# A change to a kernel

A Trainium2 kernel in raw Bass for eight cores. Each change is traced through the code before it is run; then its result is given, and at the end why.

## The inputs

From the reference program:

~~~python
D_MODEL = 1024
BATCH = 8
SEQ = 2048
DEPTH = 1
DA_HEADS = 4
DA_HEAD_DIM = 64
DA_V_DIM = 2 * DA_HEAD_DIM
RET_HEADS = 4
RET_QK_DIM = 64
RET_V_DIM = 128
RET_CHUNK = 128
Q_BLOCK = 128
D_FF = 2816
ROPE_THETA = 10000.0
EPS = 1e-6
N_MOD = 9
DA_QK_W = DA_HEADS * 2 * DA_HEAD_DIM
DA_V_W = DA_HEADS * DA_V_DIM
RET_QK_W = RET_HEADS * RET_QK_DIM
RET_V_W = RET_HEADS * RET_V_DIM
IN_SPLITS = (DA_QK_W, DA_QK_W, DA_V_W, RET_QK_W, RET_QK_W, RET_V_W, RET_V_W, D_MODEL, D_MODEL)
IN_WIDTH = 2 * DA_QK_W + DA_V_W + 2 * RET_QK_W + 2 * RET_V_W + 2 * D_MODEL
def setup_inputs(seed: int = 0) -> dict:
    key = jax.random.key(seed)
    ks = jax.random.split(key, 32)
    f32 = jnp.float32
    L = DEPTH
    D = D_MODEL
    def nrm(k, shape, scale):
        return jax.random.normal(k, shape, f32) * scale
    def gain(k, shape):
        return 1.0 + 0.05 * jax.random.normal(k, shape, f32)
    base_logit = jnp.log(2.0 ** (5.0 + jnp.arange(RET_HEADS, dtype=f32)) - 1.0)
    offset = jax.random.randint(ks[2], (BATCH, 1), 0, 1024, dtype=jnp.int32)
    positions = jnp.arange(SEQ, dtype=jnp.int32)[None, :] + offset
    return {
        'x': nrm(ks[0], (BATCH, SEQ, D), 1.0),
        'c': nrm(ks[1], (BATCH, D), 1.0),
        'positions': positions,
        'w_ada': nrm(ks[3], (L, D, N_MOD * D), D ** -0.5),
        'b_ada': nrm(ks[4], (L, N_MOD * D), 0.02),
        'norm_ffn1': gain(ks[5], (L, D)),
        'ffn1_w1': nrm(ks[6], (L, D, D_FF), D ** -0.5),
        'ffn1_w3': nrm(ks[7], (L, D, D_FF), D ** -0.5),
        'ffn1_w2': nrm(ks[8], (L, D_FF, D), D_FF ** -0.5),
        'norm_mix': gain(ks[9], (L, D)),
        'w_in': nrm(ks[10], (L, D, IN_WIDTH), D ** -0.5),
        'b_merge': nrm(ks[11], (L, 2, D), 0.02),
        'da_q_gain': gain(ks[12], (L, DA_HEAD_DIM)),
        'da_k_gain': gain(ks[13], (L, DA_HEAD_DIM)),
        'da_lambda_q1': nrm(ks[14], (L, DA_HEAD_DIM), 0.1),
        'da_lambda_k1': nrm(ks[15], (L, DA_HEAD_DIM), 0.1),
        'da_lambda_q2': nrm(ks[16], (L, DA_HEAD_DIM), 0.1),
        'da_lambda_k2': nrm(ks[17], (L, DA_HEAD_DIM), 0.1),
        'da_subln': gain(ks[18], (L, DA_V_DIM)),
        'ret_decay_f': base_logit[None] + nrm(ks[19], (L, RET_HEADS), 0.1),
        'ret_decay_b': base_logit[None] + nrm(ks[20], (L, RET_HEADS), 0.1),
        'ret_norm': gain(ks[21], (L, RET_V_DIM)),
        'w_branch_a': nrm(ks[22], (L, DA_V_W, D), DA_V_W ** -0.5),
        'w_branch_r': nrm(ks[23], (L, RET_V_W, D), RET_V_W ** -0.5),
        'w_out': nrm(ks[24], (L, D, D), D ** -0.5),
        'norm_ffn2': gain(ks[25], (L, D)),
        'ffn2_w1': nrm(ks[26], (L, D, D_FF), D ** -0.5),
        'ffn2_w3': nrm(ks[27], (L, D, D_FF), D ** -0.5),
        'ffn2_w2': nrm(ks[28], (L, D_FF, D), D_FF ** -0.5),
    }
~~~

## The kernel

This version passes the check below. Parts that the changes do not touch are left out, as marked.

~~~python
import math
import numpy as np
import concourse.bass as bass
import concourse.mybir as mybir
from concourse.bass_utils import run_bass_kernel_spmd
F32 = mybir.dt.float32
BF16 = mybir.dt.bfloat16
I32 = mybir.dt.int32
AF = mybir.ActivationFunctionType
ALU = mybir.AluOpType
AX = mybir.AxisListType
D = 1024
S = 2048
NB = 8
DFF = 2816
NCH = D // 128
# ... lines 17 to 28 left out
        self.sem = nc.alloc_semaphore(name)
# ... lines 30 to 32 left out
    def up(self, key=None, by=1):
        self.n += by
        self.now[key] = self.n
        return by
    def at(self, key):
        return 1 if self.known is None else self.known[key]
def write_program(nc, table):
    sigs = {}
    def sig(name):
        sigs[name] = Sig(nc, name, table)
        return sigs[name]
# ... lines 44 to 50 left out
    bada_d = din("b_adaT", [128, 72])
    gains_d = din("gainsT", [128, 3 * NCH])
# ... lines 53 to 57 left out
    ones_d = din("ones", [128, 128])
    blk_d = din("blk", [128, 128]); rmat_d = din("rmat", [128, 128])
    inv_d = din("inv", [128, 2])
    etab_d = din("etab", [128, 128]); diag2_d = din("diag2", [128, 128]); xe_d = din("xe", [128, 256])
    jv_d = din("jv", [128, 2])
    gqk_d = din("gqk", [128, 2]); lqk_d = din("lqk", [128, 256])
    gsub_d = din("gsubT", [128, 1]); gret_d = din("gretT", [128, 1])
    dec_d = din("dec", [128, 12]); bm_d = din("bmT", [128, 16])
    wba_d = din("w_ba", [NCH * 128, 512]); wbr_d = din("w_br", [NCH * 128, 512])
    wout_d = din("w_out", [4 * 128, 2048])
    arena = nc.alloc_sbuf_tensor('arena', [128, 207 * 256], F32)
    pp = [nc.alloc_psum_tensor('pp%d' % i, [128, 1024], F32) for i in range(4)]
    def view(off, dtype, shape, parts=128):
        n = math.prod(shape)
        es = DSIZE[dtype]
        assert off % 4 == 0 and off + n * es <= 207 * 1024, (off, shape)
        ap = arena.bitcast(dtype)[0:parts, off // es: off // es + n]
        if len(shape) == 2:
            ap = ap.rearrange("p (a b) -> p a b", a=shape[0])
        elif len(shape) == 3:
            ap = ap.rearrange("p (a b c) -> p a b c", a=shape[0], b=shape[1])
        elif len(shape) == 4:
            ap = ap.rearrange("p (a b c d) -> p a b c d", a=shape[0], b=shape[1], c=shape[2])
        return ap
    def ps(i, a=0, b=512):
        return pp[i // 2][:, (i % 2) * 512 + a:(i % 2) * 512 + b]
    def ps_bf4(i):
        base = (i % 2) * 1024
        return pp[i // 2].bitcast(BF16)[:, base:base + 512]
    def chunk(n):
        return slice(n * 128, (n + 1) * 128)
    K = 1024
    OFF_CONST = 64 * K
    OFF_FREE = 70 * K
    XT = view(0, F32, [NCH, S])
    at = [OFF_CONST]
    def const(dtype, shape):
        v = view(at[0], dtype, shape)
        at[0] += math.prod(shape) * DSIZE[dtype]
        return v
    ONESF = const(F32, [128]); IDB = const(BF16, [128])
    MOD = const(F32, [72]); BADA = const(F32, [72]); GAINS = const(F32, [24])
    CT = const(F32, [NCH]); SC = const(F32, [NCH])
    NA = const(F32, [24]); HG = const(F32, [24]); EPSC = const(F32, [1])
    BLKF = const(F32, [128]); RMB = const(BF16, [128]); INV = const(F32, [2])
    GQK = const(F32, [2]); GSUB = const(F32, [1]); GRC = const(F32, [1]); DEC = const(F32, [12])
    BM = const(F32, [16]); LGN = const(F32, [12]); LG = const(F32, [12])
    ET = const(F32, [128]); DG = const(F32, [128]); XE = const(F32, [2, 128]); JV = const(F32, [2])
    GAM = const(F32, [4]); ZET = const(F32, [8])
    NLAM = const(F32, [1]); LTMP = const(F32, [8])
    SSR = const(F32, [2, 4]); RSR = const(F32, [2, 4])
    assert at[0] <= OFF_FREE
# ... lines 110 to 115 stand in the diff
    HTG = view(OFF_FREE, BF16, [NCH, 1024])
    GT = view(OFF_FREE + 16 * K, BF16, [NFC, 1024])
    W1s = [view(OFF_FREE + 60 * K + i * 8 * K, BF16, [NCH, 256]) for i in range(3)]
    W3s = [view(OFF_FREE + 60 * K + i * 8 * K + 4 * K, BF16, [NCH, 256]) for i in range(3)]
    W2s = [view(OFF_FREE + 84 * K + i * 11 * K, BF16, [NFC, 256]) for i in range(2)]
    O_SCR = OFF_FREE + 106 * K
    SL = [view(O_SCR + i * 2 * K, F32, [512]) for i in range(2)]
    FSQ = [view(O_SCR + 4 * K + i * 2 * K, F32, [512]) for i in range(2)]
    FRS = [view(O_SCR + 8 * K + i * 2 * K, F32, [512]) for i in range(2)]
    FTM = [view(O_SCR + 12 * K + i * 2 * K, F32, [512]) for i in range(2)]
    FSQM = [view(OFF_FREE + 132 * K + i * 2 * K, F32, [512]) for i in range(2)]
    FSTM = view(OFF_FREE + 106 * K, F32, [512])
    FTMM = [view(OFF_FREE + 110 * K + i * 2 * K, F32, [512]) for i in range(2)]
    LQK = view(OFF_FREE + 134 * K, F32, [256]); PRD = view(OFF_FREE + 135 * K, F32, [128])
    POSI = view(OFF_FREE + 126 * K, I32, [512]); POSF = view(OFF_FREE + 122 * K, F32, [512])
    KI = view(OFF_FREE + 126 * K, I32, [512]); WM = view(OFF_FREE + 126 * K, F32, [512])
    KF = view(OFF_FREE + 128 * K, F32, [512])
    COSC = [view(OFF_FREE + o * K, F32, [512]) for o in (124, 120)]
    SINC = [view(OFF_FREE + o * K, F32, [512]) for o in (130, 108)]
    HTH = [view(OFF_FREE + i * 16 * K, BF16, [NCH, 1024]) for i in range(2)]
    KT = view(OFF_FREE + 32 * K, BF16, [2, S])
    VA = view(OFF_FREE + 40 * K, BF16, [NT, 2, 130])
    PT = view(OFF_FREE + 48 * K + 512, BF16, [3, 2, 512])
    WS = [view(OFF_FREE + o * K, BF16, [NCH, 256]) for o in (76, 80, 56)]
    COS = view(OFF_FREE + 60 * K, F32, [S]); SIN = view(OFF_FREE + 68 * K, F32, [S])
    OAT = view(OFF_FREE + 84 * K, BF16, [4, S])
    QT = view(OFF_FREE + 100 * K, BF16, [2, S])
    ZSb = [view(OFF_FREE + (122 + i * 2) * K, F32, [512]) for i in range(2)]
    ZRb = [view(OFF_FREE + (126 + i * 2) * K, F32, [512]) for i in range(2)]
    ZCb = [view(OFF_FREE + (130 + i * 2) * K, F32, [512]) for i in range(2)]
    ZNb = view(OFF_FREE + 134 * K, BF16, [2, 512])
    ZDb = [view(OFF_FREE + (49 + i * 2) * K, F32, [512]) for i in range(2)]
    O_EP = OFF_FREE + 110 * K
    ACS = view(O_EP, F32, [8, 129])
    T1e = view(O_EP + 4 * K + 256, F32, [4, 128]); Oe = view(O_EP + 6 * K + 256, F32, [4, 128])
    ONe = view(O_EP + 8 * K + 256, BF16, [4, 128])
    RC = view(O_EP + 9 * K + 256, F32, [4, 2]); RL = view(O_EP + 9 * K + 288, F32, [4])
    RSE = view(O_EP + 9 * K + 320, F32, [4])
    RQT = view(OFF_FREE + 100 * K, BF16, [2, S]); RKT = view(OFF_FREE + 108 * K, BF16, [2, S])
    YT = view(OFF_FREE + 100 * K, BF16, [4, S])
    VR = view(OFF_FREE + 32 * K, BF16, [NT, 512]); SG = view(OFF_FREE + 116 * K, BF16, [NT, 512])
    RB = view(OFF_FREE + 60 * K, BF16, [NT, 4, 128])
    MK = view(OFF_FREE + 48 * K, F32, [2, 2, 128]); XI = view(OFF_FREE + 50 * K, F32, [2, 2, 128])
    ST = [view(OFF_FREE + (52 + 2 * i) * K, F32, [4, 128]) for i in range(2)]
    JR = view(OFF_FREE + 52 * K, F32, [4, 128]); YG = view(OFF_FREE + 54 * K, BF16, [2, 4, 128])
    KZ = view(OFF_FREE + 132 * K, BF16, [2, 8, 64]); PR = view(OFF_FREE + 132 * K, BF16, [2, 2, 256])
    QX = [view(OFF_FREE + (56 + 2 * i) * K, BF16, [2, 2, 2, 128]) for i in range(2)]
    MG = [view(OFF_FREE + o * K, BF16, [S]) for o in (32, 36, 40, 44, 48, 124, 128, 132)]
    O_MW = [OFF_FREE + o * K for o in (76, 60)]
    MWA = [view(o, BF16, [NCH, 128]) for o in O_MW]
    MWR = [view(o + 2 * K, BF16, [NCH, 128]) for o in O_MW]
    MBA = [view(o + 4 * K, BF16, [4, 128]) for o in O_MW]
    MBR = [view(o + 5 * K, BF16, [4, 128]) for o in O_MW]
    SA = [view(OFF_FREE + (116 + i * 2) * K, F32, [512]) for i in range(2)]
    SR = [view(OFF_FREE + (120 + i * 2) * K, F32, [512]) for i in range(2)]
    WO = [view(OFF_FREE + o * K, BF16, [NCH, 256]) for o in (52, 56, 66, 70)]
    def ht(k, g):
# ... lines 173 to 179 stand in the diff
    XL = [[sig('x_loaded%d_%d' % (h, c)) for c in range(NCH)] for h in range(2)]
    W13L = [sig('w13_loaded%d' % i) for i in range(3)]
    W2L = [sig('w2_loaded%d' % i) for i in range(2)]
    POL, TBL = sig('pos_loaded'), sig('tables_spread')
    WSL = [sig('win_loaded%d' % i) for i in range(3)]
    MWL = [sig('mw_loaded%d' % i) for i in range(2)]
    WOL = [sig('wout_loaded%d' % i) for i in range(4)]
    OST = sig('out_stored')
    SIC, ADA, EPC, MODS = sig('silu_c'), sig('ada_mm'), sig('eps_set'), sig('mod_step')
    ADV = sig('ada_scaled')
    FAD = sig('ffn_norm_add')
    NSQ, NSS = sig('norm_square'), sig('norm_sum')
    NLN, NRS, NMU, HTD = sig('norm_ln'), sig('norm_rs'), sig('norm_mult'), sig('norm_ht')
    NMUP, HTV = sig('norm_mult_pool'), sig('norm_ht_dve')
    UPA, UPB, SIL, GLU, DWN, RES = (sig('up_a'), sig('up_b'), sig('silu'), sig('glu'), sig('down'), sig('residual'))
    LAMD, LAMA, ROD, ROA = sig('lam_dve'), sig('lam_act'), sig('rope_dve'), sig('rope_act')
    ZMM, ZSQ, ZSS, ZLN, ZRS, ZQN, ZCP = (sig('z_mm'), sig('z_square'), sig('z_sum'), sig('z_ln'), sig('z_rs'),
                                        sig('z_normed'), sig('z_copied'))
    ZRO, ZT1, ZT2, ZQK = sig('z_rot'), sig('z_cos'), sig('z_sin'), sig('z_done')
    ZT1P = sig('z_cos_pool')
    MSD = sig('qz_va_set')
    VMM, VCA, VCD, GCA = sig('v_mm'), sig('v_copied_act'), sig('v_copied_dve'), sig('gate_silu')
    SMM, EXP, PVM = sig('score_mm'), sig('exp'), sig('pv_mm')
    ACD, EPD, EPA = sig('acc_copied'), sig('epi_dve'), sig('epi_act')
    OTP, OCD = sig('o_transposed'), sig('o_copied')
    RSD, RSA = sig('ret_setup_dve'), sig('ret_setup_act')
    RTK, RKZ, RKV, RSC, RRB = (sig('ret_kt'), sig('ret_kz'), sig('ret_kv'), sig('ret_state'), sig('ret_state_bf'))
    RSM, RMK, RQX, RPV = sig('ret_score'), sig('ret_masked'), sig('ret_qx'), sig('ret_pv')
    RQZ = sig('ret_qx_zero')
    RSQ, RRD, RLN, RRS = sig('ret_square'), sig('ret_reduce'), sig('ret_ln'), sig('ret_rs')
    RYG, RTR, RYT = sig('ret_gated'), sig('ret_transposed'), sig('ret_done')
    MGA, MGB, MGC, MGD = sig('mg_a'), sig('mg_b'), sig('mg_ga'), sig('mg_gr')
    MSA, MSR, MM1, MM2, MMG = sig('mg_sa'), sig('mg_sr'), sig('mg_m1'), sig('mg_m2'), sig('merged')
    WOM = sig('wout_mm')
    def block_of(w_d, i, shape):
        return w_d[i * 128:(i + 1) * 128, :].rearrange("p (c n) -> p c n", c=shape)
    def win_block(c0, w):
        return win_d[c0 * D:(c0 + w) * D].rearrange("(p c n) -> p c n", p=128, c=NCH)
    x_v = x_d.rearrange("(c p) s -> p c s", p=128)
    o_v = out_d.rearrange("(c p) s -> p c s", p=128)
    w1_d, w3_d, w2_d = (f1w1_d, f2w1_d), (f1w3_d, f2w3_d), (f1w2_d, f2w2_d)
    def tok(g):
# ... lines 222 to 230 stand in the diff
                    WAL[g][k].sem, WAL[g][k].up('in', 16))
        for dst, src in ((BLKF, blk_d), (INV, inv_d), (GQK, gqk_d), (GSUB, gsub_d), (GRC, gret_d),
                         (DEC, dec_d), (BM, bm_d), (ET, etab_d), (DG, diag2_d), (JV, jv_d),
                         (LQK, lqk_d)):
            sp.dma_start(out=dst, in_=src).then_inc(CON2.sem, CON2.up('all', 16))
        sp.dma_start(out=XE, in_=xe_d.rearrange("p (a b) -> p a b", a=2)).then_inc(CON2.sem, CON2.up('all', 16))
        for c in range(NCH):
            sp.dma_start(out=XT[:, c, 1024:2048], in_=x_v[:, c, 1024:2048]).then_inc(XL[1][c].sem, XL[1][c].up('in', 16))
    def sp_ada(sp):
        for i in range(2 * NCH, 9 * NCH):
            g, k = i // NCH, i % NCH
            if i >= 2 * NCH + 2:
                sp.wait_ge(ADV.sem, ADV.at(((i - 2) // NCH, (i - 2) % NCH)))
            elif i == 2 * NCH:
                sp.wait_ge(HTD.sem, HTD.at(((0, 0), NCH - 2)))
                sp.wait_ge(HTV.sem, HTV.at(((0, 0), NCH - 1)))
            sp.dma_start(out=ADS[i % 2], in_=wada_d[i * 128:(i + 1) * 128, :]).then_inc(
                WSTL[i % 2].sem, WSTL[i % 2].up((g, k), 16))
    def act_x_loads(act):
        for c in range(NCH):
            act.dma_start(out=XT[:, c, 0:1024], in_=x_v[:, c, 0:1024]).then_inc(XL[0][c].sem, XL[0][c].up('in', 16))
    def pool_prologue(pool):
        pool.dma_start(out=IDB, in_=ident_d).then_inc(CONB.sem, CONB.up('all', 16))
        pool.dma_start(out=RMB, in_=rmat_d).then_inc(CONB.sem, CONB.up('all', 16))
# ... lines 255 to 303 stand in the diff
            for g in range(2):
                x_ready(act, 0, g, c)
                if c >= 2:
                    act.wait_ge(NSS.sem, NSS.at(((0, g), NCH - 1 - (c - 2))))
                act.activation(out=SQ0[c % 2 * 2 + g], in_=XT[:, c, tok(g)], func=AF.Square).then_inc(
                    NSQ.sem, NSQ.up(((0, g), c)))
        for g in range(2):
            act_rs(act, 0, g)
# ... lines 312 to 334 stand in the diff
    def dve_mod(dve, g):
        n, what = g // 3, g % 3
        cols = slice(g * 8, (g + 1) * 8)
        if g == 0:
            dve.wait_ge(CON.sem, CON.at('all'))
        dve.wait_ge(ADA.sem, ADA.at(g))
        dve.tensor_tensor(out=MOD[:, cols], in0=ada_ps(g), in1=BADA[:, cols], op=ALU.add).then_inc(
            MODS.sem, MODS.up(('mod', g)))
        if what == 1:
            dve.wait_ge(MODS.sem, MODS.at(('mod', g)))
            dve.scalar_tensor_tensor(out=NA[:, n * 8:(n + 1) * 8], in0=MOD[:, cols], scalar=1.0,
                                     in1=GAINS[:, n * 8:(n + 1) * 8], op0=ALU.add, op1=ALU.mult).then_inc(
                MODS.sem, MODS.up(('na', n)))
        if what == 2:
            dve.wait_ge(MODS.sem, MODS.at(('mod', g)))
            dve.tensor_scalar(out=HG[:, n * 8:(n + 1) * 8], in0=MOD[:, cols], scalar1=(1.0 if n == 1 else 0.5),
                              scalar2=None, op0=ALU.mult).then_inc(MODS.sem, MODS.up(('hg', n)))
    ADA_PLACES = ([(0, 'u', i) for i in range(5, 2 * NFC, 2)] + [(0, 'd', i) for i in range(2 * NCH)]
                  + [(1, 'u', i) for i in range(0, 2 * NFC - 4, 2)])
    assert len(ADA_PLACES) == 7 * NCH
    ADA_TERM = {place: (2 + i // NCH, i % NCH) for i, place in enumerate(ADA_PLACES)}
    ADA_SUM = {(tg, kind, i + 2): g for (tg, kind, i), (g, k) in ADA_TERM.items() if k == NCH - 1}
    def dve_ada(dve, place):
        if place in ADA_SUM:
            dve_mod(dve, ADA_SUM[place])
        if place in ADA_TERM:
            dve_ada_term(dve, *ADA_TERM[place])
    def x_ready(eng, n, g, c):
        if n == 0:
            eng.wait_ge(XL[g // 2][c].sem, XL[g // 2][c].at('in'))
        else:
            eng.wait_ge(RES.sem, RES.at((n - 1, c, g)))
    def late(n, g):
        return n == 1 and g >= 2
    def early(n, g):
        return n == 2 and g < 2
    def fsq(n, g):
        return FSQM[g % 2] if late(n, g) else FSQ[g % 2]
    def ftm(n, g, c):
        return FTMM[c % 2] if late(n, g) else (FTM[0], FSQ[0])[c % 2] if n == 1 else FTM[c % 2]
    def fst(n, g, c):
        return FSTM if late(n, g) else FTM[g % 2] if early(n, g) else FTM[c % 2]
    def sum_bank(n, g):
        return (7, 5)[g % 2] if late(n, g) else 6 + g if early(n, g) else 4 if n == 0 and g == 1 else 6
    def act_square(act, n, g, c):
        x_ready(act, n, g, c)
        if c:
            if late(n, g):
                pg, pc = (2, c) if g == 3 else (3, c - 1)
                if pc:
                    act.wait_ge(FAD.sem, FAD.at((n, pg, pc)))
            elif early(n, g):
                if c >= 2:
                    act.wait_ge(FAD.sem, FAD.at((n, g, c - 1)))
            elif c >= 3:
                act.wait_ge(FAD.sem, FAD.at((n, g, c - 2)))
            elif g % 2:
                act.wait_ge(FAD.sem, FAD.at((n, g - 1, NCH - 1)))
            elif n == 1:
                act.wait_ge(HTD.sem, HTD.at(((0, 3), NCH - 1)))
        dst = fsq(n, g) if c == 0 else fst(n, g, c)
        act.activation(out=dst, in_=XT[:, c, tok(g)], func=AF.Square).then_inc(NSQ.sem, NSQ.up(((n, g), c)))
    def dve_square_add(dve, n, g, c):
        dve.wait_ge(NSQ.sem, NSQ.at(((n, g), c)))
        if c >= 2:
            dve.wait_ge(FAD.sem, FAD.at((n, g, c - 1)))
        dve.tensor_tensor(out=fsq(n, g), in0=fsq(n, g), in1=fst(n, g, c), op=ALU.add).then_inc(
            FAD.sem, FAD.up((n, g, c)))
    def pe_square_sum(pe, n, g):
        pe.wait_ge(FAD.sem, FAD.at((n, g, NCH - 1)))
        if n == 1 and g == 0:
            pe.wait_ge(NLN.sem, NLN.at(((0, 3), 0)))
        elif g % 2 and not late(n, g) and not early(n, g):
            pe.wait_ge(NLN.sem, NLN.at(((n, g - 1), 0)))
        pe.matmul(ps(sum_bank(n, g)), lhsT=ONESF, rhs=fsq(n, g), start=True, stop=True).then_inc(
            NSS.sem, NSS.up(((n, g), 0)))
# ... lines 411 to 417 stand in the diff
        act.activation(out=FRS[g % 2], in_=FRS[g % 2], func=AF.Exp, scale=-0.5).then_inc(
            NRS.sem, NRS.up(((n, g), 0)))
    def dve_normed(dve, n, g, c):
        i = (g % 2) * NCH + c
        if c == 0:
            dve.wait_ge(NRS.sem, NRS.at(((n, g), 0)))
            if not late(n, g):
                dve.wait_ge(FAD.sem, FAD.at((n, g | 1, NCH - 1)))
        if i >= 2:
            pg, pc = (g, c - 2) if c >= 2 else (g - 1, NCH - 2 + c)
            dve.wait_ge(HTD.sem, HTD.at(((n, pg), pc)))
        dve.tensor_tensor(out=ftm(n, g, c), in0=XT[:, c, tok(g)], in1=FRS[g % 2], op=ALU.mult).then_inc(
            NMU.sem, NMU.up(((n, g), c)))
    def pool_normed(pool, n, g, c):
        if c == 1:
            pool.wait_ge(NRS.sem, NRS.at(((n, g), 0)))
        if c >= 3 or g % 2:
            pg, pc = (g, c - 2) if c >= 2 else (g - 1, NCH - 2 + c)
            pool.wait_ge(HTD.sem, HTD.at(((n, pg), pc)))
        pool.tensor_tensor(out=ftm(n, g, c), in0=XT[:, c, tok(g)], in1=FRS[g % 2], op=ALU.mult).then_inc(
            NMUP.sem, NMUP.up(((n, g), c)))
    def act_modulate(act, n, g, c):
        if late(n, g) and c % 2:
            act.wait_ge(NMUP.sem, NMUP.at(((n, g), c)))
        else:
            act.wait_ge(NMU.sem, NMU.at(((n, g), c)))
        dst = ht(c, g) if n == 1 else HTG[:, c, (g % 2) * 512:(g % 2 + 1) * 512]
        act.activation(out=dst, in_=ftm(n, g, c), func=AF.Identity,
                       scale=NA[:, n * 8 + c:n * 8 + c + 1],
                       bias=MOD[:, 3 * n * 8 + c:3 * n * 8 + c + 1]).then_inc(HTD.sem, HTD.up(((n, g), c)))
    def pool_ffn(pool, n):
        i = n // 2
        for tg in range(2):
            for j in range(11):
                sl = (j + n) % 3
                if j >= 3:
                    pool.wait_ge(UPB.sem, UPB.at((n, tg, (j - 3) * 2 + 1, 1)))
                elif tg:
                    pool.wait_ge(UPB.sem, UPB.at((n, 0, (9 + j if j < 2 else 8) * 2 + 1, 1)))
                elif n:
                    if j == 0:
# ... lines 459 to 466 stand in the diff
            for j in range(4):
                sl = j % 2
                if j >= 2:
                    pool.wait_ge(DWN.sem, DWN.at((n, tg, (j - 2) * 2 + 1, 1)))
                elif tg:
                    pool.wait_ge(DWN.sem, DWN.at((n, 0, (j + 2) * 2 + 1, 1)))
                elif n == 0:
                    pool.wait_ge(ADA.sem, ADA.at(1))
                for a, b in ((0, 6), (6, 11), (11, 17), (17, 22)):
                    pool.dma_start(out=W2s[sl][:, a:b, :], in_=block_of(w2_d[i], j, NFC)[:, a:b, :]).then_inc(
                        W2L[sl].sem, W2L[sl].up((n, tg, j), 16))
    def pe_ffn(pe, n):
        if n == 0:
            pe_prologue(pe)
        for tg in range(2):
            for m in range(2 * NFC):
                f, half, q = m // 2, m % 2, m % 2
                j, fl = f // 2, f % 2
                sl = (j + n) % 3
                if n == 0 and (tg, 'u', m) in ADA_SUM:
                    pe_ada(pe, ADA_SUM[(tg, 'u', m)])
                if fl == 0 and half == 0:
                    pe.wait_ge(W13L[sl].sem, W13L[sl].at((n, tg, j)))
                if m >= 2:
                    pe.wait_ge(GLU.sem, GLU.at((n, tg, f - 1, half)))
                elif tg:
                    pe.wait_ge(GLU.sem, GLU.at((n, 0, NFC - 1, half)))
                elif n and m == 0:
                    pe.wait_ge(RES.sem, RES.at((1, NCH - 1, 2)))
                for k in range(NCH):
                    if m < 2:
                        ht_made = HTV if n == 0 and tg == 0 and k % 2 else HTD
                        pe.wait_ge(ht_made.sem, ht_made.at(((n, tg * 2 + half), k)))
                    mm = pe.matmul(ps(2 * q), lhsT=W1s[sl][:, k, fl * 128:(fl + 1) * 128],
                                   rhs=HTG[:, k, half * 512:(half + 1) * 512], start=(k == 0), stop=(k == NCH - 1))
                mm.then_inc(UPA.sem, UPA.up((n, tg, f, half)))
                if n and tg == 0 and m == 0:
                    pe.wait_ge(RES.sem, RES.at((1, NCH - 1, 3)))
                for k in range(NCH):
                    mm = pe.matmul(ps(2 * q + 1), lhsT=W3s[sl][:, k, fl * 128:(fl + 1) * 128],
                                   rhs=HTG[:, k, half * 512:(half + 1) * 512], start=(k == 0), stop=(k == NCH - 1))
                mm.then_inc(UPB.sem, UPB.up((n, tg, f, half)))
            if tg == 0:
                pe_square_sum(pe, n, 2)
            elif n == 0:
                pe_square_sum(pe, 1, 0)
            for d in range(NCH):
                j, dl = d // 2, d % 2
                if dl == 0:
# ... lines 516 to 518 left out
                for half in range(2):
                    if n == 0 and (tg, 'd', 2 * d + half) in ADA_SUM:
                        pe_ada(pe, ADA_SUM[(tg, 'd', 2 * d + half)])
# ... lines 522 to 527 left out
                    for f in range(NFC):
                        mm = pe.matmul(ps(4 + half), lhsT=W2s[j % 2][:, f, dl * 128:(dl + 1) * 128],
                                       rhs=GT[:, f, half * 512:(half + 1) * 512], start=(f == 0), stop=(f == NFC - 1))
                    mm.then_inc(DWN.sem, DWN.up((n, tg, d, half)))
                    if n == 0 and tg and d == 0 and half == 0:
                        pe_square_sum(pe, 1, 1)
    def act_ffn(act, n):
        if n == 0:
            act_first_norm(act)
        for tg in range(2):
            for m in range(2 * NFC):
# ... lines 539 to 542 left out
                elif tg:
# ... lines 544 to 557 left out
            elif n == 0:
# ... lines 559 to 569 left out
    def dve_ffn(dve, n):
        if n == 0:
            dve_first_norm(dve)
        for tg in range(2):
            for m in range(2 * NFC):
# ... lines 575 to 577 left out
                if n == 0 and tg == 0 and m == 0:
                    dve.wait_ge(ADA.sem, ADA.at(1))
# ... lines 580 to 591 left out
            for d in range(NCH):
                for half in range(2):
                    g = tg * 2 + half
                    dve.wait_ge(DWN.sem, DWN.at((n, tg, d, half)))
                    dve.scalar_tensor_tensor(out=XT[:, d, tok(g)], in0=ps(4 + half),
                                             scalar=HG[:, n * 8 + d:n * 8 + d + 1], in1=XT[:, d, tok(g)],
# ... lines 598 to 609 left out
            elif n == 0:
# ... lines 611 to 619 left out
    def dve_lam_sums(dve):
        dve.wait_ge(CON2.sem, CON2.at('all'))
# ... lines 622 to 640 left out
    def act_lam(act):
        act.wait_ge(CON2.sem, CON2.at('all'))
# ... lines 643 to 647 left out
    def sp_pos(sp):
        sp.wait_ge(ADV.sem, ADV.at((8, NCH - 1)))
        sp.dma_start(out=POSI, in_=pos_d).then_inc(POL.sem, POL.up('in', 16))
    def sp_tables(sp, br):
        if br == 0:
            sp.wait_ge(UPB.sem, UPB.at((0, 1, NFC - 1, 1)))
        else:
            sp.wait_ge(ZQK.sem, ZQK.at((('k', 1), 1, 3)))
        for key, dst, src in (('sin', SIN, SINC[br]), ('cos', COS, COSC[br])):
            sp.wait_ge(ROA.sem, ROA.at((br, key)))
            for b in range(4):
                for q in range(4):
                    sp.dma_start(out=dst[q * 32:(q + 1) * 32, tok(b)], in_=src[b * 32:(b + 1) * 32, :]).then_inc(
                        TBL.sem, TBL.up(br, 16))
    def dve_tables(dve, br, part):
# ... lines 663 to 678 left out
        dst, shift, w = ((SINC[br], 0.0, 's'), (COSC[br], math.pi / 2, 'c'))[part - 1]
        step(dve.tensor_scalar(out=dst, in0=ang, scalar1=shift, scalar2=None, op0=ALU.add), w + 'a')
        step(dve.tensor_scalar(out=KF, in0=dst, scalar1=PI_LO, scalar2=None, op0=ALU.is_gt), w + 'g')
        step(dve.tensor_scalar(out=WM, in0=dst, scalar1=-PI_LO, scalar2=None, op0=ALU.is_lt), w + 'l')
        step(dve.scalar_tensor_tensor(out=dst, in0=KF, scalar=-TWO_PI, in1=dst, op0=ALU.mult, op1=ALU.add), w + 'p')
        step(dve.scalar_tensor_tensor(out=dst, in0=WM, scalar=TWO_PI, in1=dst, op0=ALU.mult, op1=ALU.add), w + 'm')
        step(dve.tensor_scalar(out=dst, in0=dst, scalar1=PI_LO, scalar2=-PI_LO, op0=ALU.min, op1=ALU.max), w + 'x')
# ... lines 686 to 690 left out
    LOADS = [('q', 0), ('k', 0), ('v', 0), ('q', 1), ('k', 1), ('v', 1),
# ... lines 692 to 700 left out
    def pool_win(pool, load):
# ... lines 702 to 705 left out
        if i >= 3:
            mm, key = last_mm(LOADS[i - 3])
            pool.wait_ge(mm.sem, mm.at(key))
        elif i < 2:
# ... lines 710 to 716 left out
    ZBANK = (0, 1, 6)
    def pe_qk_product(pe, us, pr, i):
# ... lines 719 to 726 left out
        elif pr and i == 2:
            pe.wait_ge(ACD.sem, ACD.at((0, 1, 3, 2)))
        for k in range(NCH):
            mm = pe.matmul(ps(ZBANK[i % 3]), lhsT=WS[sl][:, k, hl * 128:(hl + 1) * 128], rhs=ht(k, g),
                           start=(k == 0), stop=(k == NCH - 1))
        mm.then_inc(ZMM.sem, ZMM.up(us[i]))
    def pe_qk(pe, pr):
        us = pair_units(pr)
        if pr == 0:
            pe.wait_ge(CON2.sem, CON2.at('all'))
            pe.wait_ge(CONB.sem, CONB.at('all'))
# ... lines 738 to 779 left out
    def dve_qk(dve, pr):
# ... lines 781 to 783 left out
        for i in range(len(us) + 1):
# ... lines 785 to 791 left out
            if i >= 1:
# ... lines 793 to 795 left out
                dve.tensor_tensor(out=ZDb[b], in0=ps(4 + b), in1=SIN[:, tok(g)], op=ALU.mult).then_inc(
# ... lines 797 to 799 left out
                dst = QT if load[0] == 'q' else KT
                dve.tensor_tensor(out=dst[:, hl, tok(g)], in0=ZCb[b], in1=ZDb[b], op=ALU.add).then_inc(
                    ZQK.sem, ZQK.up(u))
    def pool_qk(pool, pr):
        for i, u in enumerate(pair_units(pr)):
# ... lines 805 to 809 left out
            pool.tensor_tensor(out=ZCb[i % 2], in0=ZNb[:, i % 2, :], in1=COS[:, tok(u[2])], op=ALU.mult).then_inc(
                ZT1P.sem, ZT1P.up(u))
    RET_UNITS = [((z, pr), 0, g) for pr in range(2) for z in ('rq', 'rk') for g in range(4)]
    def pe_rqk(pe):
        us = RET_UNITS
        for i in range(len(us) + 1):
            if i < len(us):
# ... lines 817 to 822 left out
                for k in range(NCH):
                    mm = pe.matmul(ps(i % 3), lhsT=WS[sl][:, k, 0:128], rhs=ht(k, g), start=(k == 0),
                                   stop=(k == NCH - 1))
                mm.then_inc(ZMM.sem, ZMM.up(us[i]))
            if i == 3:
                pe_da_out(pe, 1, 1, 3)
            if i >= 1:
# ... lines 830 to 832 left out
                elif i == 2:
# ... lines 834 to 845 left out
    def pool_rqk(pool):
        pool.wait_ge(TBL.sem, TBL.at(1))
        for i, u in enumerate(RET_UNITS):
            pool.wait_ge(ZCP.sem, ZCP.at(u))
            pool.tensor_tensor(out=ZCb[i % 2], in0=ZNb[:, i % 2, :], in1=COS[:, tok(u[2])], op=ALU.mult).then_inc(
# ... lines 851 to 853 left out
    def dve_rqk(dve):
        dve.wait_ge(TBL.sem, TBL.at(1))
        for i, u in enumerate(RET_UNITS):
            load, _, g = u
            dve.wait_ge(ZRO.sem, ZRO.at(u))
            dve.tensor_tensor(out=ZSb[i % 2], in0=ps(3 + i % 2), in1=SIN[:, tok(g)], op=ALU.mult).then_inc(
# ... lines 860 to 862 left out
            dst = RQT if load[0] == 'rq' else RKT
            dve.tensor_tensor(out=dst[:, load[1], tok(g)], in0=ZCb[i % 2], in1=ZSb[i % 2], op=ALU.add).then_inc(
# ... lines 865 to 876 left out
    def pe_tokens(pe, load, tiles=range(NT)):
        sl = SLOT[load]
        for tt in tiles:
# ... lines 880 to 885 left out
            elif load == ('rg', 1):
                pe.wait_ge(GCA.sem, GCA.at((('rg', 0), NT - 2 + b)))
            elif load == ('rg', 0) or load == ('rv', 1):
                cp = VCA if b == 0 else VCD
                pe.wait_ge(cp.sem, cp.at((('rv', 1 if load[0] == 'rg' else 0), NT - 2 + b)))
            elif load != ('v', 0):
                pe.wait_ge(OCD.sem, OCD.at((0 if load == ('v', 1) else 1, 1, 3)))
            for k in range(NCH):
                mm = pe.matmul(ps(6 + b, 0, 256), lhsT=ht_tile(k, tt), rhs=WS[sl][:, k, 0:256],
                               start=(k == 0), stop=(k == NCH - 1))
            mm.then_inc(VMM.sem, VMM.up((load, tt)))
# ... lines 897 to 906 left out
    def v_src(load, b):
        src = ps(6 + b, 0, 256)
        return src.rearrange("p (h d) -> p h d", h=2) if load[0] == 'v' else src
    DA_STEPS = [(hl, qg, kt) for hl in range(2) for qg in range(4) for kt in range(NT)]
    DA_RS, DA_OUT = 9, 11
    def pe_da_scores(pe, pr, i):
# ... lines 913 to 915 left out
        elif i == 0:
            pe.wait_ge(ZQK.sem, ZQK.at((('k', pr), 1, 3)))
        for m in range(2):
            rows = slice(m * 64, (m + 1) * 64)
            mm = pe.matmul(ps(2 * (i % 2) + m), lhsT=KT[rows, hl, chunk(kt)], rhs=QT[rows, hl, tok(qg)],
                           start=True, stop=True)
        mm.then_inc(SMM.sem, SMM.up((pr, hl, qg, kt)))
    def pe_da_pv(pe, pr, i):
# ... lines 924 to 929 left out
        for j in range(8):
# ... lines 931 to 934 left out
            mm = pe.matmul(ps(4 + j // 3, c, c + 129), lhsT=PT[:, i % 3, m, chunk(qt)], rhs=VA[:, kt, hl, 0:129],
                           start=(kt == 0 and j % 3 == 0), stop=(kt == NT - 1), skip_group_check=True)
        mm.then_inc(PVM.sem, PVM.up((pr, hl, qg, kt)))
# ... lines 938 to 967 left out
    def dve_da(dve, pr):
        for hl in range(2):
            for qg in range(4):
# ... lines 971 to 981 left out
                acc = ACS.rearrange("p (t m) c -> p t m c", m=2)
                step(dve.reciprocal(out=RC, in_=acc[:, :, :, 128]), 'rc')
                step(dve.tensor_scalar(out=RL, in0=RC[:, :, 1], scalar1=NLAM[:, 0:1], scalar2=None, op0=ALU.mult), 'rl')
                dve.tensor_tensor(out=T1e, in0=acc[:, :, 1, 0:128], in1=RL.unsqueeze(2).to_broadcast([128, 4, 128]),
                                  op=ALU.mult).then_inc(EPD.sem, EPD.up(u + ('t1',)))
                step(dve.tensor_tensor(out=Oe, in0=acc[:, :, 0, 0:128], in1=RC[:, :, 0:1].to_broadcast([128, 4, 128]),
# ... lines 988 to 995 left out
                dve.tensor_scalar(out=OAT[:, pr * 2 + hl, tok(qg)], in0=ps_bf4(7), scalar1=GSUB[:, 0:1], scalar2=None,
# ... lines 997 to 1036 left out
    def pe_rt_kv(pe, sl):
# ... lines 1038 to 1043 left out
        for di, n in enumerate((sl, NT - 1 - sl)):
            for pr in range(2):
                for hh in range(2):
                    c, h = (di * 2 + pr) * 128, pr * 2 + hh
                    mm = pe.matmul(ps(2 + sl % 2, c, c + 128)[hh * 64:(hh + 1) * 64, :],
                                   lhsT=KZ[:, sl % 2, di * 4 + h, :], rhs=VR[:, n, h * 128:(h + 1) * 128],
                                   start=True, stop=True)
        mm.then_inc(RKV.sem, RKV.up(sl))
# ... lines 1052 to 1079 left out
    def pe_rt_scores(pe, n):
        if n >= 2:
            pe.wait_ge(RMK.sem, RMK.at(n - 2))
        elif n == 1:
            pe.wait_ge(RSC.sem, RSC.at(NSL - 1))
        for h in range(4):
            pr, rows = h // 2, slice((h % 2) * 64, (h % 2 + 1) * 64)
            mm = pe.matmul(ps(2 * (n % 2) + h % 2, pr * 128, (pr + 1) * 128), lhsT=RKT[rows, pr, chunk(n)],
                           rhs=RQT[rows, pr, chunk(n)], start=True, stop=True)
        mm.then_inc(RSM.sem, RSM.up(n))
    def rt_y(n):
        return 4 + n % 3
    def pe_rt_pv(pe, n):
# ... lines 1093 to 1100 left out
        for h in range(4):
            pr, hh = h // 2, h % 2
            out = ps(rt_y(n), h * 128, (h + 1) * 128)
            mm = pe.matmul(out, lhsT=PR[:, n % 2, hh, pr * 128:(pr + 1) * 128], rhs=VR[:, n, h * 128:(h + 1) * 128], start=(h == 0), stop=False,
                           skip_group_check=True)
            for di in range(2):
                if n != di * (NT - 1):
                    mm = pe.matmul(out, lhsT=QX[n % 2][:, hh, pr, di, :], rhs=RB[:, n, di * 2 + pr, :], start=False,
                                   stop=(di == 1 or n == NT - 1), skip_group_check=True)
        mm.then_inc(RPV.sem, RPV.up(n))
# ... lines 1111 to 1211 left out
    def pool_merge(pool, d):
# ... lines 1213 to 1215 left out
        elif d == 0:
# ... lines 1217 to 1219 left out
        for dst, src in ((MWA[sl], win_block(3072 + d * 128, 128)), (MWR[sl], win_block(4096 + d * 128, 128)),
                         (MBA[sl], block_of(wba_d, d, 4)), (MBR[sl], block_of(wbr_d, d, 4))):
            pool.dma_start(out=dst, in_=src).then_inc(MWL[sl].sem, MWL[sl].up(d, 16))
# ... lines 1223 to 1229 left out
    def pe_merge(pe):
        for d in range(NCH):
            sl = d % 2
            pe.wait_ge(MWL[sl].sem, MWL[sl].at(d))
            for tq in range(4):
# ... lines 1235 to 1239 left out
                elif b == 1:
# ... lines 1241 to 1244 left out
                for c in range(4):
                    mm = pe.matmul(ps(b * 4), lhsT=MBA[sl][:, c, :], rhs=OAT[:, c, tok(tq)], start=(c == 0),
                                   stop=(c == 3))
                mm.then_inc(MGA.sem, MGA.up((d, tq)))
                for c in range(4):
                    mm = pe.matmul(ps(b * 4 + 1), lhsT=MBR[sl][:, c, :], rhs=YT[:, c, tok(tq)], start=(c == 0),
                                   stop=(c == 3))
                mm.then_inc(MGB.sem, MGB.up((d, tq)))
                for k in range(NCH):
                    mm = pe.matmul(ps(b * 4 + 2), lhsT=MWA[sl][:, k, :], rhs=ht(k, tq), start=(k == 0),
                                   stop=(k == NCH - 1))
                mm.then_inc(MGC.sem, MGC.up((d, tq)))
                for k in range(NCH):
                    mm = pe.matmul(ps(b * 4 + 3), lhsT=MWR[sl][:, k, :], rhs=ht(k, tq), start=(k == 0),
                                   stop=(k == NCH - 1))
                mm.then_inc(MGD.sem, MGD.up((d, tq)))
    OUT_STEPS = [(d, 2 * th + tl) for th in range(2) for d in range(NCH) for tl in range(2)]
    def pe_out(pe):
        for s, (d, tq) in enumerate(OUT_STEPS):
# ... lines 1264 to 1272 left out
            for k in range(NCH):
                mm = pe.matmul(ps(s % 2), lhsT=WO[j][:, k, dl * 128:(dl + 1) * 128], rhs=MG[k][:, tok(tq)],
                               start=(k == 0), stop=(k == NCH - 1))
            mm.then_inc(WOM.sem, WOM.up((d, tq)))
# ... lines 1277 to 1287 left out
    def dve_out(dve):
        dve.wait_ge(MODS.sem, MODS.at(('hg', 1)))
        for s, (d, tq) in enumerate(OUT_STEPS):
            dve.wait_ge(WOM.sem, WOM.at((d, tq)))
            dve.scalar_tensor_tensor(out=XT[:, d, tok(tq)], in0=ps(s % 2), scalar=HG[:, 8 + d:9 + d],
                                     in1=XT[:, d, tok(tq)], op0=ALU.mult, op1=ALU.add).then_inc(
# ... lines 1294 to 1313 left out
    def dve_merge(dve):
        for d in range(NCH):
            for tq in range(4):
# ... lines 1317 to 1327 left out
                dve.tensor_tensor(out=MG[d][:, tok(tq)], in0=SA[b], in1=SR[b], op=ALU.add).then_inc(
                    MMG.sem, MMG.up((d, tq)))
    def sp_out(sp):
        for tg in range(2):
            for d in range(NCH):
                sp.wait_ge(RES.sem, RES.at((2, d, tg * 2 + 1)))
                sp.dma_start(out=o_v[:, d, tg * 1024:(tg + 1) * 1024],
                             in_=XT[:, d, tg * 1024:(tg + 1) * 1024]).then_inc(OST.sem, OST.up((tg, d), 16))
        sp.wait_ge(OST.sem, OST.at((1, NCH - 1)))
    with nc.Block() as block:
# ... lines 1338 to 1408 left out
        def _(sp):
            sp_prologue(sp)
            sp_ada(sp)
            sp_pos(sp)
            sp_tables(sp, 0)
            sp_tables(sp, 1)
            sp_out(sp)
# ... lines 1416 to 1422 left out
def _consts():
    return {
        "ident": np.eye(128, dtype=np.float32),
        "ones": np.ones((128, 128), dtype=np.float32),
        "blk": np.kron(np.eye(2, dtype=np.float32), np.ones((64, 64), dtype=np.float32)),
# ... lines 1428 to 1434 left out
def _rmat():
    r = np.zeros((128, 128), dtype=np.float32)
    for m in range(128):
        src = (m // 64) * 64 + ((m % 64) + 32) % 64
        r[src, m] = -1.0 if m % 64 < 32 else 1.0
# ... lines 1440 to 1502 left out
~~~

## The check

Each version is built for the chip and then run in the instruction-level simulator with its race detector on. The run must end, and the outputs must be finite and agree with the reference within bounds. A version can fail by a data race, a semaphore race, a deadlock, NaN or inf, wrong values, a read of memory that it has not written, or a refusal by the build. The simulator fills memory that was never written with NaN and refuses most reads of bytes that still belong to an earlier tile. The race detector takes semaphore waits and drains, with what follows from them, as order. Queue order serves between TensorE's matmuls and transposes, except in the row-tile case below; on another engine it does not order a compute instruction's write after an earlier compute instruction's read, whatever the distance. It also counts as data races, when nothing orders them, two engines on one PSUM bank and 32-partition quadrant, reads included; two matmuls from different row tiles of one tiling mode into one bank and quadrant; and two Pool instructions in which different Q7 cores both read or both write the same 16 partitions, the cores being counted from each operand's start partition. A wait on an engine's compute instruction covers its earlier compute instructions. Most reads of SBUF or PSUM bytes last written under another tensor's name are refused, padding included.

## Change 1, to the kernel above

~~~diff
--- before.py
+++ after.py
@@ -110,6 +110,7 @@
     ADP = [view(OFF_FREE + 16 * K + i * 4 * K, F32, [1024]) for i in range(11)]
     ADP += [view(OFF_FREE + 84 * K + i * 4 * K, F32, [1024]) for i in range(5)]
     ACCA = view(OFF_FREE + 122 * K, F32, [1024])
+    ACCF = [view(OFF_FREE + (76 + i * 4) * K, F32, [1024]) for i in range(2)]
     SQ0 = [view(OFF_FREE + (106 + i * 2) * K, F32, [512]) for i in range(4)]
     NM0 = [[view(OFF_FREE + (o + c * 2) * K, F32, [512]) for c in range(NCH)] for o in (118, 16)]
     ADS = [view(OFF_FREE + 126 * K + i * 4 * K, F32, [1024]) for i in range(2)]
@@ -173,7 +174,7 @@
         return HTH[g // 2][:, k, (g % 2) * 512:(g % 2 + 1) * 512]
     def ht_tile(k, tt):
         return HTH[tt // 8][:, k, (tt % 8) * 128:(tt % 8 + 1) * 128]
-    CTL = sig('c_loaded')
+    CTL, ONL = sig('c_loaded'), sig('ones_loaded')
     CON, CONB, CON2 = sig('const_loaded'), sig('constb_loaded'), sig('const2_loaded')
     WAL = [[sig('wada_loaded%d_%d' % (g, k)) for k in range(NCH)] for g in range(2)]
     WSTL = [sig('wada_staged%d' % i) for i in range(2)]
@@ -222,9 +223,11 @@
         return slice(g * 512, (g + 1) * 512)
     def sp_prologue(sp):
         sp.dma_start(out=CT, in_=cT_d).then_inc(CTL.sem, CTL.up('in', 16))
-        for dst, src in ((ONESF, ones_d), (BADA, bada_d), (GAINS, gains_d)):
-            sp.dma_start(out=dst, in_=src).then_inc(CON.sem, CON.up('all', 16))
+        sp.dma_start(out=ONESF, in_=ones_d).then_inc(ONL.sem, ONL.up('in', 16))
         for g in range(2):
+            if g:
+                for dst, src in ((BADA, bada_d), (GAINS, gains_d)):
+                    sp.dma_start(out=dst, in_=src).then_inc(CON.sem, CON.up('all', 16))
             for k in range(NCH):
                 i = g * NCH + k
                 sp.dma_start(out=ADP[i], in_=wada_d[i * 128:(i + 1) * 128, :]).then_inc(
@@ -255,49 +258,48 @@
     def act_prologue(act):
         act.wait_ge(CTL.sem, CTL.at('in'))
         act.activation(out=SC, in_=CT, func=AF.Silu).then_inc(SIC.sem, SIC.up('silu'))
+    def acc_of(g):
+        return ACCF[g] if g < 2 else ACCA
     def dve_ada_term(dve, g, k):
+        acc = acc_of(g)
         i = g * NCH + k
-        dve.wait_ge(WSTL[i % 2].sem, WSTL[i % 2].at((g, k)))
+        if g < 2:
+            dve.wait_ge(WAL[g][k].sem, WAL[g][k].at('in'))
+            src = ADP[i]
+        else:
+            dve.wait_ge(WSTL[i % 2].sem, WSTL[i % 2].at((g, k)))
+            src = ADS[i % 2]
         if k == 0:
-            if g == 2:
+            if g == 0:
+                dve.wait_ge(SIC.sem, SIC.at('silu'))
+            elif g == 2:
                 dve.wait_ge(HTD.sem, HTD.at(((0, 0), NCH - 2)))
-            else:
+            elif g > 2:
                 dve.wait_ge(ADA.sem, ADA.at(g - 1))
-            dve.tensor_scalar(out=ACCA, in0=ADS[i % 2], scalar1=SC[:, 0:1], scalar2=None, op0=ALU.mult).then_inc(
+            dve.tensor_scalar(out=acc, in0=src, scalar1=SC[:, 0:1], scalar2=None, op0=ALU.mult).then_inc(
                 ADV.sem, ADV.up((g, k)))
         else:
             dve.wait_ge(ADV.sem, ADV.at((g, k - 1)))
-            dve.scalar_tensor_tensor(out=ACCA, in0=ADS[i % 2], scalar=SC[:, k:k + 1], in1=ACCA, op0=ALU.mult,
+            dve.scalar_tensor_tensor(out=acc, in0=src, scalar=SC[:, k:k + 1], in1=acc, op0=ALU.mult,
                                      op1=ALU.add).then_inc(ADV.sem, ADV.up((g, k)))
     def ada_ps(g):
         return ps(5, 0, 8) if g == 1 else ps(7, 0, 8)
     def pe_ada(pe, g):
         pe.wait_ge(ADV.sem, ADV.at((g, NCH - 1)))
+        acc = acc_of(g)
         for j in range(8):
-            mm = pe.matmul(ada_ps(g)[:, j:j + 1], lhsT=ACCA[:, j * 128:(j + 1) * 128], rhs=ONESF[:, 0:1],
+            mm = pe.matmul(ada_ps(g)[:, j:j + 1], lhsT=acc[:, j * 128:(j + 1) * 128], rhs=ONESF[:, 0:1],
                            start=True, stop=True)
         mm.then_inc(ADA.sem, ADA.up(g))
-    def pe_ada_first(pe, g, k):
-        if g == 0 and k == 0:
-            pe.wait_ge(SIC.sem, SIC.at('silu'))
-        pe.wait_ge(WAL[g][k].sem, WAL[g][k].at('in'))
-        for j in range(8):
-            mm = pe.matmul(ada_ps(g)[:, j:j + 1], lhsT=ADP[g * NCH + k][:, j * 128:(j + 1) * 128],
-                           rhs=SC[:, k:k + 1], start=(k == 0 and j == 0), stop=(k == NCH - 1),
-                           skip_group_check=True)
-        if k == NCH - 1:
-            mm.then_inc(ADA.sem, ADA.up(g))
     def pe_prologue(pe):
+        pe.wait_ge(ONL.sem, ONL.at('in'))
         for c in range(NCH):
-            pe_ada_first(pe, 0, c)
-            if c == 0:
-                pe.wait_ge(CON.sem, CON.at('all'))
             for g in range(2):
                 pe.wait_ge(NSQ.sem, NSQ.at(((0, g), c)))
                 pe.matmul(ps(sum_bank(0, g)), lhsT=ONESF, rhs=SQ0[c % 2 * 2 + g], start=(c == 0),
                           stop=(c == NCH - 1)).then_inc(NSS.sem, NSS.up(((0, g), NCH - 1 - c)))
-        for k in range(NCH):
-            pe_ada_first(pe, 1, k)
+        for g in range(2):
+            pe_ada(pe, g)
     def act_first_norm(act):
         act.wait_ge(EPC.sem, EPC.at('set'))
         for c in range(NCH):
@@ -312,23 +314,26 @@
         act.wait_ge(MODS.sem, MODS.at(('na', 0)))
         for g in range(2):
             for c in range(0, NCH, 2):
-                act.wait_ge(NMU.sem, NMU.at(((0, g), c)))
+                act.wait_ge(NMUP.sem, NMUP.at(((0, g), c)))
                 act.activation(out=HTG[:, c, tok(g)], in_=NM0[g][c], func=AF.Identity, scale=NA[:, c:c + 1],
                                bias=MOD[:, c:c + 1]).then_inc(HTD.sem, HTD.up(((0, g), c)))
+    def pool_first_normed(pool, g):
+        pool.wait_ge(NRS.sem, NRS.at(((0, g), 0)))
+        if g:
+            pool.wait_ge(ADV.sem, ADV.at((0, 3)))
+        for c in range(NCH):
+            pool.tensor_tensor(out=NM0[g][c], in0=XT[:, c, tok(g)], in1=FRS[g], op=ALU.mult).then_inc(
+                NMUP.sem, NMUP.up(((0, g), c)))
     def dve_first_norm(dve):
         for g in range(2):
-            dve.wait_ge(NRS.sem, NRS.at(((0, g), 0)))
-            if g:
-                dve.wait_ge(ADA.sem, ADA.at(0))
-            for c in range(NCH):
-                dve.tensor_tensor(out=NM0[g][c], in0=XT[:, c, tok(g)], in1=FRS[g], op=ALU.mult).then_inc(
-                    NMU.sem, NMU.up(((0, g), c)))
+            for k in range(NCH):
+                dve_ada_term(dve, g, k)
         dve_mod(dve, 0)
         dve_mod(dve, 1)
         dve.wait_ge(MODS.sem, MODS.at(('na', 0)))
         for g in range(2):
             for c in range(1, NCH, 2):
-                dve.wait_ge(NMU.sem, NMU.at(((0, g), c)))
+                dve.wait_ge(NMUP.sem, NMUP.at(((0, g), c)))
                 dve.tensor_scalar(out=HTG[:, c, tok(g)], in0=NM0[g][c], scalar1=NA[:, c:c + 1],
                                   scalar2=MOD[:, c:c + 1], op0=ALU.mult, op1=ALU.add).then_inc(
                     HTV.sem, HTV.up(((0, g), c)))
@@ -411,7 +416,8 @@
     def act_rs(act, n, g):
         act.wait_ge(NSS.sem, NSS.at(((n, g), 0)))
         if g >= 2:
-            act.wait_ge(NMU.sem, NMU.at(((n, g - 2), NCH - 1)))
+            before = NMU if n else NMUP
+            act.wait_ge(before.sem, before.at(((n, g - 2), NCH - 1)))
         act.activation(out=FRS[g % 2], in_=ps(sum_bank(n, g)), func=AF.Ln, scale=1.0 / D, bias=EPSC).then_inc(
             NLN.sem, NLN.up(((n, g), 0)))
         act.wait_ge(NLN.sem, NLN.at(((n, g), 0)))
@@ -459,8 +465,13 @@
                         pool.wait_ge(MGD.sem, MGD.at((NCH - 2, 3)))
                     else:
                         pool.wait_ge(WOM.sem, WOM.at((5 if j == 1 else 7, 3)))
+                elif j == 0:
+                    pool.wait_ge(WAL[0][3].sem, WAL[0][3].at('in'))
                 elif j == 1:
-                    pool.wait_ge(WAL[1][4].sem, WAL[1][4].at('in'))
+                    pool_first_normed(pool, 0)
+                elif j == 2:
+                    pool_first_normed(pool, 1)
+                    pool.wait_ge(ADA.sem, ADA.at(1))
                 for dst, src in ((W1s[sl], w1_d[i]), (W3s[sl], w3_d[i])):
                     pool.dma_start(out=dst, in_=block_of(src, j, NCH)).then_inc(
                         W13L[sl].sem, W13L[sl].up((n, tg, j), 16))
~~~

### Trace

1. Hunks in diff order.
   - `ACCF`: two F32 [1024] views at OFF_FREE+76K and +80K.
   - `ONL`: a new signal for ONESF.
   - `sp_prologue`: ONESF goes on ONL. BADA and GAINS move behind the eight g=0 ADP loads, on CON.
   - `dve_ada_term`: now also serves g=0 and 1, from ADP into ACCF. `pe_ada` takes `acc_of(g)`. `pe_ada_first` is removed. `pe_prologue` runs the sums, then `pe_ada(0)` and `pe_ada(1)`.
   - First norm: the products XT*FRS into NM0 move from DVE (NMU) to Pool (NMUP). ACT and DVE wait on NMUP.
   - `act_rs`: for n=0, g>=2, waits on NMUP.
   - `pool_ffn`: new waits and calls at j=0, 1 and 2.

2. Addresses, relative to OFF_FREE.
   - ACCF[0] is 76–80K and ACCF[1] is 80–84K.
   - ADP[0..10] is 16–60K; ADP[11..15] is 84–104K.
   - W1s/W3s slot 0 is 60–68K, slot 1 is 68–76K, slot 2 is 76–84K. ACCF therefore lies exactly under slot 2.
   - NM0[0] is 118–134K; NM0[1] is 16–32K, over ADP[0..3].
   - SQ0 is 106–114K, FRS 114–118K, W2s 84–106K.
   - ACCF adds no arena bytes.

3. Can the slot 2 weight DMA land on ACCF while it is in use? For n=0, `sl = (j + n) % 3`, so slot 2 is first filled at j=2. There Pool runs `pool.wait_ge(ADA.sem, ADA.at(1))` before the DMA. ADA(1) is incremented by the last matmul of `pe_ada(1)`, which follows `pe_ada(0)` on the queue, and matmuls complete in order. Both reads of ACCF are finished, and each `pe_ada` waited for ADV (g,7), so the DVE writes are too. Slots 0 and 1 touch neither ADP nor ACCF, so j=0 and j=1 need no such wait.

4. DVE terms.
   - Trip g=0,k=0: DVE waits for WAL[0][0] (16) and SIC, reads ADP[0] and SC[:,0:1], writes ACCF[0] as its first writer, ADV=1.
   - Trip g=0,k=4: waits for WAL[0][4] and ADV=4, then reads and rewrites ACCF[0]. That read-after-write is covered by its semaphore.
   - Trip g=1,k=0: takes no accumulator wait, but ACCF[1] is a fresh buffer and SC was already waited for. Index i=8 reads ADP[8].
   - Last trip: ADV=16.
   - Then g=2,k=0 writes ACCA with value 17; its HTD wait and WSTL wait stand as before. Keys come out of `up` in program order, so the numbers shift consistently, and only DVE increments ADV.
   - Operands are fp32 SBUF tensors with a [P,1] pointer scalar, which VectorE takes.

5. Is ONESF loaded before PE reads it? `pe.wait_ge(ONL.sem, ONL.at('in'))` stands first in `pe_prologue`, value 16 from one DMA, so no other increment can meet it. The CON 'all' total becomes 32, and `dve_mod(0)` waits for it before BADA; that wait also covers GAINS for `dve_mod(1)`. The removed PE wait on CON carried only ONESF for PE.

6. PSUM. `ada_ps(0)` is bank 7 and `ada_ps(1)` is bank 5; sums use bank 6 (g=0) and bank 4 (g=1). Each of eight matmuls has `start=True, stop=True` on its own column. The Trainium skill's PSUM page says first_mm clears bits over the bank, not data, so columns already written keep their values, and nothing accumulates afterwards. DVE reads bank 7 while PE may be writing bank 5, and ACT's Ln reads 6 and 4: distinct banks. Bank 7 is next written by `pe_ada(2)` after ADV (2,7), which follows `dve_mod(0)` on DVE. Up-projections use banks 0–3, and bank 5 is next reused by the down-projection, much later. The value is the sum over k and partitions of w*SC, the same quantity as before.

7. Pool writes of NM0[0]. Pool waits for NRS ((0,0),0). That follows Ln, which follows NSS, the last sum over all eight NSQ, each after its XL load; XT and FRS[0] are therefore ready. No earlier tenant of 118–134K appears in the prologue: SQ0 and FRS end at 118K. Does FTM, ACCA or ADS later overwrite it early? ADS is loaded after HTD ((0,0),6) and HTV ((0,0),7). ACCA's first write follows WSTL of that DMA and so both waits. FTM (118–122K) is written by ACT squares in the FFN; whether they precede the first UPA wait lies in omitted act_ffn lines, and this diff does not alter them. Both consumers waited for NMUP.

8. Pool writes of NM0[1] over ADP[0..3]. `pool.wait_ge(ADV.sem, ADV.at((0, 3)))` is the fourth ADV increment: DVE has read ADP[0], [1], [2] and [3], each after its load. The old guard, ADA(0), was on PE reads that no longer exist, so this wait matches the new reader. ADP[4] starts at 32K, clear of NM0[1].

9. Later tenants of ADP. GT (16–60K) is written by DVE, which takes `dve.wait_ge(ADA.sem, ADA.at(1))` at m=0; ADA(1) implies all sixteen terms. For NM0[1] under GT, the first GT row sits on NM0[1][0], an ACT read, and row f=1 on NM0[1][1], a DVE read. PE's m=1 matmul waits for HTD/HTV of g=1 before any m=2 product exists. W2s over ADP[11..15]: `elif n == 0` waits for ADA(1).

10. FRS and XT reuse. `act_rs(0,2)` rewrites FRS[0] after NMUP ((0,0),7), and g=3 rewrites FRS[1] after NMUP ((0,1),7): exactly the Pool reads. XT residual writes by DVE come after DVE waited for NMUP ((0,1),7), covering every Pool read of XT in the first norm. Remaining printed uses of NMU for n=0 concern `dve_normed` keys; whether an omitted line still names ((0,0),c) cannot be read. `late` waits for NMUP use n=1 keys, after values 1–16 on the same Pool queue.

11. Cycle check. Pool j=0 waits for a DMA. At j=1 it waits for NRS, which needs ACT and PE, neither waiting for Pool weights yet. At j=2 it needs NRS g=1, ADV(0,3) and ADA(1). ADA(1) needs DVE terms and PE sums, neither of which waits for NMUP. DVE reaches its NMUP waits after `dve_mod(1)`, and Pool has issued both norms before its ADA wait. ACT's NMUP waits come after its squares and act_rs. No cycle. The setter of EPC is not printed.

12. Forecast: the riskiest new accesses are Pool's NM0[1] writes over ADP[0..3], closed by the wait for ADV (0,3), and the slot 2 weights over ACCF, closed by ADA(1). No fault follows from the printed lines; a pass is expected.

Verdict before the run: it passes the check (chance of passing: 88 in 100).

### Result

The version passed the check. It also gave the right result on a Trainium2 chip.

## Why change 1 passed

A near version failed with a semaphore race:

~~~text
SemaphoreRace: SP (I-17087) increments semaphore 101:const_loaded from 16 to 32 and is not ordered after PE (I-46)'s wait for it >= 16, which can be met by SP (I-17078) (incremented it to 16) and also by this update: on hardware the wait may pass after either.
~~~

From that version to this one:

~~~diff
--- before.py
+++ after.py
@@ -175,5 +175,5 @@
     def ht_tile(k, tt):
         return HTH[tt // 8][:, k, (tt % 8) * 128:(tt % 8 + 1) * 128]
-    CTL = sig('c_loaded')
+    CTL, ONL = sig('c_loaded'), sig('ones_loaded')
     CON, CONB, CON2 = sig('const_loaded'), sig('constb_loaded'), sig('const2_loaded')
     WAL = [[sig('wada_loaded%d_%d' % (g, k)) for k in range(NCH)] for g in range(2)]
@@ -224,5 +224,5 @@
     def sp_prologue(sp):
         sp.dma_start(out=CT, in_=cT_d).then_inc(CTL.sem, CTL.up('in', 16))
-        sp.dma_start(out=ONESF, in_=ones_d).then_inc(CON.sem, CON.up('ones', 16))
+        sp.dma_start(out=ONESF, in_=ones_d).then_inc(ONL.sem, ONL.up('in', 16))
         for g in range(2):
             if g:
@@ -293,5 +293,5 @@
         mm.then_inc(ADA.sem, ADA.up(g))
     def pe_prologue(pe):
-        pe.wait_ge(CON.sem, CON.at('ones'))
+        pe.wait_ge(ONL.sem, ONL.at('in'))
         for c in range(NCH):
             for g in range(2):
~~~

The place most easily broken is the early wait of PE for ONESF. This change splits the constants: ONESF is still loaded first, while BADA and GAINS move behind the eight g=0 ADP loads. PE needs only ONESF, so a wait for that load's count of 16 alone must not share a counter with later loads that are ordered neither after the wait nor after ONESF's load.

The near version put ONESF on CON under key 'ones' and had PE run `pe.wait_ge(CON.sem, CON.at('ones'))`, that is, const_loaded >= 16. All DMAs on CON come from SP, which waits for nothing between them, so BADA's load can raise CON to 32 while ordered neither after PE's wait nor after ONESF's load. The message names that pair: I-17078 brings the count to 16, I-17087 to 32. The rule comes from the message, and the Trainium skill's DMA page gives the hardware reason: engines finish independently, so a later DMA's partial increments can fill an earlier count.

Here `ONL.up('in', 16)` is that semaphore's only increment, and `pe.wait_ge(ONL.sem, ONL.at('in'))` asks for all of it. On CON only BADA and GAINS remain, and `CON.at('all')` is 32, the full total.

The moved buffers hold too: `ADV.at((0, 3))` guards ADP[0..3] under NM0[1], and `ADA.at(1)` guards ACCF under weight slot 2.

The trace in hindsight. The forecast was right. Step 5 decided it: one DMA on ONL, "so no other increment can meet it", and CON's total of 32; this is the near version's fault, closed by the right line. Steps 3 and 8 close the two overlaps in SBUF, with recounted addresses that hold.

Step 7 left FTM's first writes to omitted act_ffn lines, step 9 gives no order for the m=0 write of GT row 0 against ACT's read of NM0[1][0] (PE's m=0 product waits only for g=0, and the rest lies in omitted lines), step 10 left open an unseen NMU key, and step 11 noted that EPC's setter is not printed. The pass settles these for the simulator; the stated chip run gave the right result as well.

To carry over. When a change moves some of the DMAs that share a semaphore behind other loads, check that every wait on it asks for the full total of increments that can be in flight, that each increment a wait does not count is ordered after that wait or after the increments it counts, or that the early operand has a semaphore of its own.
